# A change to a kernel

A Trainium2 kernel in Tile. Each change is traced through the code before it is run; then its result is given, and at the end why.

## The inputs

From the reference program:

~~~python
D_MODEL = 1024
BATCH = 1
SEQ = 256
DEPTH = 1
DEC_BATCH = 8
DEC_SEQ = 4
PAST_LEN = 1024
PAGE_SIZE = 128
D_PLE = 256
A_GROUPS = 4
A_WIDTH = 128
A_CHUNK = 128
A_DIM = A_GROUPS * A_WIDTH
B_HEADS = 8
B_HEAD_DIM = 64
B_DIM = B_HEADS * B_HEAD_DIM
MOBA_BLOCK = 256
MOBA_TOPK = 3
Q_BLOCK = 64
D_FF = 4 * D_MODEL
IN_DIM = 2 * A_DIM + 3 * B_DIM
EPS = 1e-6
kernel_name = "hymba_gmlp_moba_decode_step"
_drawn_inputs = setup_inputs
def setup_inputs(seed: int = 0) -> dict:
    key = jax.random.key(seed)
    ks = jax.random.split(key, 24)
    n_pages = PAST_LEN // PAGE_SIZE
    n_used = DEC_BATCH * n_pages
    n_pool = n_used + (n_used + 3) // 4
    f32 = jnp.float32
    nrm = lambda k, shp, sc: jax.random.normal(k, shp, f32) * sc
    gain = lambda k, shp: 1.0 + 0.05 * jax.random.normal(k, shp, f32)
    page_table = jax.random.permutation(ks[6], n_pool)[:n_used].reshape(DEC_BATCH, n_pages).astype(jnp.int32)
    return {
        "x_prompt": nrm(ks[0], (BATCH, SEQ, D_MODEL), 1.0),
        "x_sample": nrm(ks[1], (DEC_BATCH, DEC_SEQ, D_MODEL), 1.0),
        "p_prompt": nrm(ks[2], (DEPTH, BATCH, SEQ, D_PLE), 1.0),
        "p_sample": nrm(ks[3], (DEPTH, DEC_BATCH, DEC_SEQ, D_PLE), 1.0),
        "cache_k": nrm(ks[4], (DEPTH, n_pool, PAGE_SIZE, B_HEADS, B_HEAD_DIM), 1.0),
        "cache_v": nrm(ks[5], (DEPTH, n_pool, PAGE_SIZE, B_HEADS, B_HEAD_DIM), 1.0),
        "page_table": page_table,
        "ln1": gain(ks[7], (DEPTH, D_MODEL)),
        "w_in": nrm(ks[8], (DEPTH, D_MODEL, IN_DIM), D_MODEL ** -0.5),
        "a_v_norm": gain(ks[9], (DEPTH, A_GROUPS, A_WIDTH)),
        "a_ws": nrm(ks[10], (DEPTH, A_GROUPS, A_CHUNK, A_CHUNK), A_CHUNK ** -0.5),
        "a_bs": gain(ks[11], (DEPTH, A_GROUPS, A_CHUNK)),
        "q_norm": gain(ks[12], (DEPTH, B_HEAD_DIM)),
        "k_norm": gain(ks[13], (DEPTH, B_HEAD_DIM)),
        "w_out": nrm(ks[14], (DEPTH, A_DIM + B_DIM, D_MODEL), (A_DIM + B_DIM) ** -0.5),
        "ln2": gain(ks[15], (DEPTH, D_MODEL)),
        "w_up": nrm(ks[16], (DEPTH, D_MODEL, D_FF), D_MODEL ** -0.5),
        "w_down": nrm(ks[17], (DEPTH, D_FF, D_MODEL), D_FF ** -0.5),
        "ln3": gain(ks[18], (DEPTH, D_MODEL)),
        "w_ple_gate": nrm(ks[19], (DEPTH, D_MODEL, D_MODEL), D_MODEL ** -0.5),
        "w_ple_proj": nrm(ks[20], (DEPTH, D_PLE, D_MODEL), D_PLE ** -0.5),
        "ple_norm": gain(ks[21], (DEPTH, D_MODEL)),
    }
def setup_inputs(seed=0):
    import zlib
    import numpy as np
    out = dict(_drawn_inputs(seed))
    spreads = {}
    factors = {'a_bs': 2.705, 'q_norm': 8.0, 'ln3': 8.0, 'ple_norm': 3.587}
    for name, (base, spread) in spreads.items():
        noise = np.random.default_rng([zlib.crc32(name.encode()), seed]).standard_normal(out[name].shape)
        drawn = base * np.exp(spread * noise) if base else spread * noise
        out[name] = __import__('jax').numpy.asarray(drawn.astype(out[name].dtype))
    for name, factor in factors.items():
        out[name] = (out[name] * factor).astype(out[name].dtype)
    return out
~~~

## The kernel

This version passes the check below.

~~~python
from contextlib import ExitStack
import concourse.bass as bass
import concourse.tile as tile
from concourse import mybir
from concourse._compat import with_exitstack
F32 = mybir.dt.float32
F32R = mybir.dt.float32r
I32 = mybir.dt.int32
AF = mybir.ActivationFunctionType
OP = mybir.AluOpType
AX = mybir.AxisListType
N = 288
NP = 256
NS = 32
D = 1024
EPS = 1e-6
SCALE = 0.125
NEG = -1e30
NRAW = 4
NHI = 3
NKV = 4
NTMP = 7
NWARM = 10
NPOOL = 80
W_POOL = 32
ORDER = (
    "r w w w l w T w w T w w T w w T w w m w T w w T w T A T S G G T A s G G T w T w A T A w P w T T T T E w w w w E"
).split()
PLE = [4 + i for i, t in enumerate([t for t in ORDER if t in "wE"]) if t == "E"]
@with_exitstack
def tile_decode_step(ctx: ExitStack, tc: tile.TileContext, w, xT, pT, kT, vP, pt, vec, const, aws, abd, abs_,
                     y_o, k_o, vp_o, vs_o, s_o):
    nc = tc.nc
    pe, act, dve, pool, sp = nc.tensor, nc.scalar, nc.vector, nc.gpsimd, nc.sync
    sb = ctx.enter_context(tc.tile_pool(name="sb", bufs=1))
    ps = ctx.enter_context(tc.tile_pool(name="ps", bufs=1, space=bass.MemoryType.PSUM))
    uid = [0]
    def stile(shape, tag, bufs=1, dt=F32):
        uid[0] += 1
        return sb.tile(shape, dt, name=f"{tag}_{uid[0]}", tag=tag, bufs=bufs)
    def ptile(tag, bufs):
        uid[0] += 1
        return ps.tile([128, 512], F32, name=f"{tag}_{uid[0]}", tag=tag, bufs=bufs)
    def mm_ps():
        return ptile("mm", 3)
    def misc_ps():
        return ptile("misc", 3)
    def s_ps():
        return ptile("S", 2)
    def tmp():
        return stile([128, N], "tmp", NTMP)
    pt_sb = stile([1, 64], "pt", dt=I32)
    vec_sb = stile([128, 38], "vec")
    cst = stile([128, 732], "const")
    aws_sb = stile([128, 4, 128], "aws")
    abd_sb = stile([NS, 4, NS], "abd")
    abs_sb = stile([128, 4, 128], "abs")
    ones = stile([128, 128], "ones")
    eps = stile([128, 1], "eps")
    pool.dma_start(pt_sb, pt)
    dve.tensor_scalar(pt_sb, pt_sb, NPOOL - 1, 0, op0=OP.min, op1=OP.max)
    sp.dma_start(vec_sb, vec)
    dve.memset(ones, 1.0)
    dve.memset(eps, EPS)
    first = stile([128, 1], "first")
    act.activation(first, eps, AF.Abs_reciprocal_sqrt)
    heps = stile([128, 1], "heps")
    dve.memset(heps, -0.5 * EPS)
    ln1 = lambda k: vec_sb[:, k:k + 1]
    ln2 = lambda k: vec_sb[:, 8 + k:9 + k]
    ln3 = lambda k: vec_sb[:, 16 + k:17 + k]
    plen = lambda k: vec_sb[:, 24 + k:25 + k]
    avn = lambda k: vec_sb[:, 32 + k:33 + k]
    qng = vec_sb[:, 36:37]
    kng = vec_sb[:, 37:38]
    ident = cst[:, 0:128]
    cmask = cst[:, 128:384]
    blk = cst[:, 384:512]
    omask = cst[:, 512:576]
    hmask = cst[:, 576:584]
    sel = cst[:, 584:600]
    iota = cst[:, 600:604]
    tri = cst[:, 604:732]
    h = stile([128, 8, N], "h")
    early = stile([128, 8 * N], "e")
    Qbd = stile([128, 4 * N], "T6")
    pool.memset(Qbd, 0.0)
    Qb = Qbd[:, :1024].rearrange("p (j b q h) -> p j b q h", j=4, b=8, q=4, h=8)
    NW = w.shape[0]
    raw, hi, lo = {}, {}, {}
    def load_w(c, parts=1):
        raw[c] = stile([128, 1024], "raw", NRAW)
        n = 1024 // parts
        for i in range(parts):
            (pool if 6 <= c < W_POOL else sp).dma_start(raw[c][:, n * i:n * i + n], w[c][:, n * i:n * i + n])
    def split_hi(c, a=0, b=1024):
        if a == 0:
            hi[c] = stile([128, 1024], "hi", NHI, F32R)
        act.activation(hi[c][:, a:b], raw[c][:, a:b], AF.Copy)
    def split_lo(c, a=0, b=1024):
        if a == 0:
            lo[c] = stile([128, 1024], "lo", NHI, F32R)
        dve.tensor_tensor(lo[c][:, a:b], raw[c][:, a:b], hi[c][:, a:b].bitcast(F32), OP.subtract)
    kvt, pages = {}, {}
    def load_page(t, i):
        if i == 0:
            kvt[t] = stile([128, 4096], "kv", NKV)
        g, kind, n = t // 8, (t // 4) % 2, t % 4
        idx = (4 * g + i // 2) * 8 + 2 * n + i % 2
        if idx // 4 not in pages:
            pages[idx // 4] = nc.values_load_multi_w_load_instructions(
                pt_sb[0:1, idx // 4 * 4:idx // 4 * 4 + 4], (sp.engine,), min_val=0, max_val=NPOOL - 1,
                skip_runtime_bounds_check_because="the table is clamped to the pool on the chip")[1]
        src = (vP if kind else kT)[bass.ds(pages[idx // 4][idx % 4], 1)].rearrange("o p f -> p (o f)")
        sp.dma_start(kvt[t][:, 512 * i:512 * (i + 1)], src)
    cur = {"w": 4, "page": 0, "used": 0, "split": 4, "wn": 0, "pe": 0.0}
    def pump():
        while cur["w"] < min(cur["split"] + NRAW, NW):
            load_w(cur["w"])
            cur["w"] += 1
        while cur["page"] < min(8 * (cur["used"] + NKV), 128):
            load_page(*divmod(cur["page"], 8))
            cur["page"] += 1
    pending = []
    def resume(gen):
        r = next(gen, None)
        if r is None:
            return
        if isinstance(r, tuple):
            pending.append([0, 1, cur["pe"] + r[0], gen])
        else:
            pending.append([r, 0 if r else 2, 0.0, gen])
    def due(phase):
        while True:
            q = next((q for q in pending if q[0] == 0 and q[1] == phase and q[2] <= cur["pe"]), None)
            if q is None:
                return
            pending.remove(q)
            resume(q[3])
            if phase == 1:
                due(2)
    def step(unit=None, weights=None):
        if weights is not None:
            cur["wn"] = weights
            while cur["split"] <= weights:
                split_hi(cur["split"])
                split_lo(cur["split"])
                cur["split"] += 1
        ahead = [c for c in range(cur["split"], cur["wn"] + 3) if c in raw]
        for c in ahead:
            split_hi(c)
        for q in pending:
            q[0] = max(q[0] - 1, 0)
        due(0)
        due(1)
        if unit is not None:
            resume(unit)
        for c in ahead:
            split_lo(c)
            cur["split"] = c + 1
        pump()
        due(2)
    def lacks(*names):
        return any(done.get(k, 0) < n for k, n in names)
    def need(*names):
        while lacks(*names):
            assert pending, names
            for q in list(pending):
                if q in pending:
                    pending.remove(q)
                    resume(q[3])
    def drain():
        while pending:
            for q in pending:
                q[2] = 0.0
            step()
    done = {}
    def finish(name):
        done[name] = done.get(name, 0) + 1
    def mm(out, lhsT, rhs, us, **kw):
        pe.matmul(out, lhsT=lhsT, rhs=rhs, **kw)
        cur["pe"] += us
    def tr(out, src, us=0.11):
        pe.transpose(out, src, ident)
        cur["pe"] += us
    def mm3(out, wh, wl, xh, xl, start, stop):
        cur["pe"] += 0.4
        pe.matmul(out, lhsT=wh, rhs=xh, start=start, stop=False)
        pe.matmul(out, lhsT=wh, rhs=xl, start=False, stop=False)
        pe.matmul(out, lhsT=wl, rhs=xh, start=False, stop=stop)
    def split(dh, dl, src, scale=None):
        if scale is None:
            act.activation(dh, src, AF.Copy)
            dve.tensor_tensor(dl, src, dh.bitcast(F32), OP.subtract)
        else:
            act.activation(dh, src, AF.Copy, scale=scale)
            dve.scalar_tensor_tensor(dl, src, scale, dh.bitcast(F32), OP.mult, OP.subtract)
    def stat(src, lhsT):
        p = misc_ps()
        mm(p[:, :N], lhsT, src, 0.49, start=True, stop=True)
        return p[:, :N]
    def rsqrt_act(ss, count):
        y, v, y2 = tmp(), tmp(), tmp()
        act.activation(y, ss, AF.Abs_reciprocal_sqrt, bias=eps, scale=1.0 / count)
        act.activation(v, ss, AF.Identity, bias=heps, scale=-0.5 / count)
        act.activation(y2, y, AF.Square)
        return y, v, y2
    def rsqrt_dve(r, y, v, y2):
        dve.tensor_tensor(v, v, y2, OP.mult)
        dve.scalar_tensor_tensor(r, v, 1.5, y, OP.add, OP.mult)
    def g_rstd(name, acc):
        t = rsqrt_act(stat(acc, ones), D)
        yield 0
        st[name] = stile([128, N], "rs", 2)
        rsqrt_dve(st[name], *t)
    st = {}
    def k8(c, A, B, p=None):
        p = mm_ps() if p is None else p
        for k in range(8):
            s = slice(128 * k, 128 * k + 128)
            mm3(p[:, :N], hi[c][:, s], lo[c][:, s], A[:, k], B[:, k], k == 0, k == 7)
        return p[:, :N]
    def load_x(eng, a, b):
        eng.dma_start(h[:, a:b], xT[:, a:b])
    load_x(act, 0, 1)
    load_w(0, 2)
    load_x(act, 1, 2)
    load_x(act, 2, 4)
    load_x(act, 4, 6)
    load_w(1, 2)
    load_w(2, 2)
    load_w(3, 2)
    load_x(sp, 6, 8)
    sp.dma_start(cst, const)
    Ah = stile([128, 8, N], "Ah", dt=F32R)
    Al = stile([128, 8, N], "Al", dt=F32R)
    sqx = [stile([128, 4, N], "T2"), stile([128, 4, N], "T3")]
    xacc = tmp()
    warm = misc_ps()
    for _ in range(NWARM):
        pe.matmul(warm[:, 0:128], lhsT=ones, rhs=ones, start=True, stop=True)
    qp = [s_ps(), s_ps(), mm_ps(), mm_ps()]
    for c in range(4):
        for i in range(2):
            k = 2 * c + i
            split(Ah[:, k], Al[:, k], h[:, k], ln1(k))
            split_hi(c, 512 * i, 512 * i + 512)
            split_lo(c, 512 * i, 512 * i + 512)
            for j in range(4):
                s = slice(512 * i + 128 * j, 512 * i + 128 * j + 128)
                mm3(qp[j][:, :N], hi[c][:, s], lo[c][:, s], Ah[:, k], Al[:, k], k == 0, k == 7)
        if c % 2:
            act.activation(sqx[c // 2], h[:, 2 * c - 2:2 * c + 2], AF.Square)
    pump()
    dve.tensor_tensor(sqx[0], sqx[0], sqx[1], OP.add)
    dve.tensor_tensor(sqx[0][:, 0:2], sqx[0][:, 0:2], sqx[0][:, 2:4], OP.add)
    dve.tensor_tensor(xacc, sqx[0][:, 0], sqx[0][:, 1], OP.add)
    def load_p():
        t = stile([128, 4 * N], "T5")
        p_sb = t[:, :2 * N].rearrange("p (k n) -> p k n", k=2)
        act.dma_start(p_sb, pT)
        t = stile([128, 4 * N], "T6").bitcast(F32R)
        st["p"] = [t[:, 2 * N * i:2 * N * i + 2 * N].rearrange("p (k n) -> p k n", k=2) for i in range(2)]
        split(*st["p"], p_sb)
    def u_ple(c, i):
        ph, pl = st["p"]
        ps = []
        for j in range(4):
            p = mm_ps() if j % 2 else misc_ps()
            ps.append(p)
            for k in range(2):
                s = slice(512 * k + 128 * j, 512 * k + 128 * j + 128)
                mm3(p[:, :N], hi[c][:, s], lo[c][:, s], ph[:, k], pl[:, k], k == 0, k == 1)
            if j % 2:
                if j == 3:
                    yield 1
                else:
                    due(1)
                if "e" not in st:
                    st["e"] = stile([128, 8, N], "e")
                e = st["e"]
                for jj in (j - 1, j):
                    act.activation(e[:, 4 * i + jj], ps[jj][:, :N], AF.Copy)
    def g_embed():
        acc = stile([128, N], "acc", 1)
        e = st["e"]
        act.activation(acc, e[:, 0], AF.Square)
        for m in range(1, 8):
            yield 1
            q = tmp()
            act.activation(q, e[:, m], AF.Square)
            dve.tensor_tensor(acc, acc, q, OP.add)
        yield (3.0,)
        t = rsqrt_act(stat(acc, ones), D)
        yield 0
        r = stile([128, N], "rs", 2)
        rsqrt_dve(r, *t)
        for m in range(8):
            yield 1
            dve.scalar_tensor_tensor(e[:, m], e[:, m], plen(m), r, OP.mult, OP.mult)
    def in_tile(c, name, tag):
        j = c % 4
        finish("in")
        if j == 0:
            st[name] = stile([128, 4, N], tag)
        return j, st[name][:, j]
    def u_qk(c, name, tag, g):
        p = qp[c][:, :N] if c < 4 else k8(c, Ah, Al, misc_ps() if c == 5 else None)
        yield 1
        j, dst = in_tile(c, name, tag)
        dve.tensor_tensor(dst, p, st["r1"], OP.mult)
        sq = tmp()
        act.activation(sq, dst, AF.Square)
        yield (3.3 if c < 2 else 6.4 if c < 4 else 6,)
        t = rsqrt_act(stat(sq, blk), 64)
        yield 0
        r = tmp()
        rsqrt_dve(r, *t)
        dve.scalar_tensor_tensor(dst, dst, g, r, OP.mult, OP.mult)
        finish(name)
        if name == "q":
            for hh in range(2):
                pp = slice(64 * hh, 64 * hh + 64)
                src = dst[pp, NP:N].rearrange("p (b q) -> p b q", b=8)
                if hh:
                    act.activation(Qb[pp, j, :, :, 2 * j + hh], src, AF.Copy)
                else:
                    dve.tensor_copy(Qb[pp, j, :, :, 2 * j + hh], src)
    def nat(src, dst_p, dst_s):
        p = misc_ps()
        for c in range(2):
            tr(p[:, 128 * c:128 * c + 128], src[:, 128 * c:128 * c + 128])
        tr(p[0:NS, 256:384], src[:, NP:N])
        act.activation(dst_p, p[:, 0:256].rearrange("p (c f) -> p c f", c=2), AF.Copy)
        act.activation(dst_s, p[0:NS, 256:384], AF.Copy)
    vn_p = stile([128, 2, 512], "vnp")
    vn_s = stile([NS, 512], "vns")
    def u_v(c):
        p = k8(c, Ah, Al)
        yield 1
        j, dst = in_tile(c, "v", "T4")
        dve.tensor_tensor(dst, p, st["r1"], OP.mult)
        yield (2.0,)
        f = slice(128 * j, 128 * j + 128)
        nat(dst, vn_p[:, :, f], vn_s[:, f])
        finish("v")
    def u_a(c):
        p = k8(c, Ah, Al)
        yield 1
        j, dst = in_tile(c, "a", "T1")
        dve.tensor_tensor(dst, p, st["r1"], OP.mult)
        act.activation(dst, dst, AF.Gelu_apprx_tanh)
        sq = early[:, 384 * j:384 * j + N]
        act.activation(sq, dst, AF.Square)
        st[f"sq{j}"] = sq
        if j < 3:
            return
        for i in range(2):
            yield (2.5,)
            ts = [rsqrt_act(stat(st[f"sq{j}"], ones), 128) for j in (2 * i, 2 * i + 1)]
            yield 0
            for j in (2 * i, 2 * i + 1):
                r = tmp()
                rsqrt_dve(r, *ts[j % 2])
                dst = st["a"][:, j]
                dve.scalar_tensor_tensor(dst, dst, avn(j), r, OP.mult, OP.mult)
        for j in range(4):
            if j % 2 == 0:
                yield (3.0,)
            t = early[:, 384 * j:384 * j + 384]
            st[f"an{j}"] = t
            nat(st["a"][:, j], t[:, :256].rearrange("p (c f) -> p c f", c=2), t[0:NS, 256:384])
            finish("a")
    def u_u(c):
        p = k8(c, Ah, Al)
        yield 1
        j, dst = in_tile(c, "u", "T5")
        dve.tensor_tensor(dst, p, st["r1"], OP.mult)
        act.activation(dst, dst, AF.Gelu_apprx_tanh)
        finish("u")
    def mix():
        if "m" not in st:
            st["m"] = (stile([128, 8, N], "Ah", dt=F32R), stile([128, 8, N], "Al", dt=F32R))
        return st["m"]
    def u_g(g):
        need(("u", 4), ("a", 4))
        an = st[f"an{g}"]
        p = misc_ps()
        cur["pe"] += 1.0
        for c in range(2):
            pe.matmul(p[:, 128 * c:128 * c + 128], lhsT=an[:, 128 * c:128 * c + 128], rhs=aws_sb[:, g, :],
                      start=True, stop=True)
        pe.matmul(p[:, NP:N], lhsT=an[0:NS, 256:384], rhs=abd_sb[:, g, :], start=True, stop=True)
        yield 1
        Mh, Ml = mix()
        t = tmp()
        dve.tensor_tensor(t[:, :NP].rearrange("p (c t) -> p c t", c=2), p[:, :NP].rearrange("p (c t) -> p c t", c=2),
                          abs_sb[:, g:g + 1, :].to_broadcast([128, 2, 128]), OP.add)
        dve.tensor_tensor(t[:, NP:].rearrange("p (b t) -> p b t", b=8), p[:, NP:N].rearrange("p (b t) -> p b t", b=8),
                          abs_sb[:, g:g + 1, 0:4].to_broadcast([128, 8, 4]), OP.add)
        dve.tensor_tensor(t, t, st["u"][:, g], OP.mult)
        act.activation(Mh[:, g], t, AF.Copy)
        yield 0
        dve.tensor_tensor(Ml[:, g], t, Mh[:, g].bitcast(F32), OP.subtract)
        finish("g")
    def u_A(j):
        qn, kn = st["q"], st["k"]
        need(("q", 4), ("k", 4))
        S = [misc_ps(), misc_ps()]
        for q0, c0, n in ((0, 0, 128), (128, 256, 256)):
            for hh in range(2):
                pp = slice(64 * hh, 64 * hh + 64)
                mm(S[hh][:, c0:c0 + n], qn[pp, j, q0:q0 + 128], kn[pp, j, 0:n], 0.21, start=True, stop=True,
                   tile_position=(64 * hh, 0))
        yield 1
        mx = stile([128, 4], "pmx", 2)
        sm = stile([128, 4], "psm", 2)
        if j % 2:
            P = [early[:, 1536:1920], early[:, 1920:2304]]
        else:
            P = [stile([128, 384], "PP", 2) for _ in range(2)]
        for hh in range(2):
            for i, (a, b) in enumerate(((0, 128), (256, 512))):
                dve.tensor_tensor_reduce(P[hh][:, 128 * i:128 * i + b - a], S[hh][:, a:b], cmask[:, 256 - b + a:], 1.0,
                                         -3e38, OP.add, OP.max, mx[:, 2 * hh + i:2 * hh + i + 1])
        dve.tensor_scalar(mx, mx, -SCALE, None, op0=OP.mult)
        for hh in range(2):
            for i, (a, b) in enumerate(((0, 128), (128, 384))):
                act.activation(P[hh][:, a:b], P[hh][:, a:b], AF.Exp, bias=mx[:, 2 * hh + i:2 * hh + i + 1], scale=SCALE,
                               accum_out=sm[:, 2 * hh + i:2 * hh + i + 1])
        yield 0
        dve.reciprocal(sm, sm)
        for hh in range(2):
            for i, (a, b) in enumerate(((0, 128), (128, 384))):
                dve.tensor_scalar(P[hh][:, a:b], P[hh][:, a:b], sm[:, 2 * hh + i:2 * hh + i + 1], None, op0=OP.mult)
        yield (6.0,)
        PT = [stile([128, 384], "PPT", 4) for _ in range(2)]
        for hh in range(2):
            p = misc_ps()
            for c in range(3):
                tr(p[:, 128 * c:128 * c + 128], P[hh][:, 128 * c:128 * c + 128])
            if hh:
                dve.tensor_copy(PT[hh], p[:, 0:384])
            else:
                act.activation(PT[hh], p[:, 0:384], AF.Copy)
        yield (2.0,)
        while lacks(("v", 4), ("in", 20)):
            yield (1.0,)
        Mh, Ml = mix()
        p = misc_ps()
        for kt, n in ((0, 256), (1, 128)):
            for hh in range(2):
                f = slice(128 * j + 64 * hh, 128 * j + 64 * hh + 64)
                mm(p[64 * hh:64 * hh + 64, 256 - n:256], vn_p[:, kt, f], PT[hh][:, 256 * kt:256 * kt + n], 0.21,
                   start=kt == 0, stop=kt == 1, tile_position=(0, 64 * hh))
        yield 1
        split(Mh[:, 4 + j, :NP], Ml[:, 4 + j, :NP], p[:, 0:256])
        finish("A")
    def u_K(t):
        need(("q", 4))
        g, n = t // 8, t % 4
        kt = kvt[t].rearrange("p (b j c s) -> p b j c s", b=4, j=2, c=4)
        if n % 2 == 0:
            st[f"S{n // 2}"] = s_ps()
        S = st[f"S{n // 2}"]
        c0 = 256 * (n % 2)
        for j in range(4):
            for b in range(4):
                q0 = 256 * j + 128 * g + 32 * b
                pe.matmul(S[32 * b:32 * b + 32, c0:c0 + 256].rearrange("p (j s) -> p j s", j=2),
                          lhsT=Qbd[:, q0:q0 + 32], rhs=kt[:, b, :, j, :],
                          start=j == 0, stop=j == 3, tile_position=(0, 32 * b))
        cur["pe"] += 1.9
        if n == 3:
            need(("k", 4))
            po = misc_ps()
            for j in range(4):
                pe.matmul(po[:, 0:NS], lhsT=Qbd[:, 256 * j + 128 * g:256 * j + 128 * g + 128],
                          rhs=st["k"][:, j, NP:N], start=j == 0, stop=j == 3)
        cur["used"] += 1
        yield 1
        if n == 0:
            st["bs"] = stile([128, 4], "bs", 2)
            st["bm"] = stile([128, 5], "bm", 2)
            st["ow"] = stile([128, NS], "ow", 2)
        bs, bm, ow = st["bs"], st["bm"], st["ow"]
        dve.tensor_reduce(bs[:, n:n + 1], S[:, c0:c0 + 256], AX.X, OP.add)
        dve.tensor_reduce(bm[:, n:n + 1], S[:, c0:c0 + 256], AX.X, OP.max)
        if n < 3:
            return
        S0, S1 = st["S0"], st["S1"]
        dve.tensor_tensor(ow, po[:, 0:NS], omask[:, 32 * g:32 * g + 32], OP.add)
        dve.tensor_reduce(bm[:, 4:5], ow, AX.X, OP.max)
        P = stile([128, 4 * N], "T4" if g else "T5")
        s1 = stile([128, 8], "s1", 2)
        w4 = stile([128, 4], "w4", 2)
        b5 = stile([128, 5], "b5", 2)
        dve.tensor_reduce(s1[:, 0:1], bs, AX.X, OP.min)
        dve.scalar_tensor_tensor(w4, bs, s1[:, 0:1], iota, OP.is_le, OP.mult)
        dve.tensor_reduce(s1[:, 1:2], w4, AX.X, OP.max)
        dve.tensor_scalar(b5[:, 0:4], w4, s1[:, 1:2], NEG, op0=OP.is_equal, op1=OP.mult)
        dve.memset(b5[:, 4:5], 0.0)
        dve.tensor_tensor(bm, bm, b5, OP.add)
        dve.tensor_reduce(s1[:, 2:3], bm, AX.X, OP.max)
        dve.tensor_scalar(b5, b5, s1[:, 2:3], SCALE, op0=OP.subtract, op1=OP.mult)
        sm = stile([128, 5], "sm", 2)
        for n in range(4):
            act.activation(P[:, 256 * n:256 * n + 256], (S0, S1)[n // 2][:, 256 * (n % 2):256 * (n % 2) + 256],
                           AF.Exp, bias=b5[:, n:n + 1], scale=SCALE, accum_out=sm[:, n:n + 1])
        act.activation(P[:, 1024:1056], ow, AF.Exp, bias=b5[:, 4:5], scale=SCALE, accum_out=sm[:, 4:5])
        yield 0
        rs = stile([128, 1], "rsum", 2)
        dve.tensor_reduce(rs, sm, AX.X, OP.add)
        dve.reciprocal(rs, rs)
        st[f"rs{g}"] = rs
        yield (2.5,)
        PT = stile([128, 4 * N], "PT")
        for i in range(2):
            p = misc_ps()
            for c in range(4):
                tr(p[:, 128 * c:128 * c + 128], P[:, 512 * i + 128 * c:512 * i + 128 * c + 128])
            if i:
                dve.tensor_copy(PT[:, 512 * i:512 * i + 512], p)
            else:
                act.activation(PT[:, 512 * i:512 * i + 512], p, AF.Copy)
        p = misc_ps()
        tr(p[0:NS, 0:128], P[:, 1024:1056])
        dve.tensor_copy(PT[0:NS, 1024:1152], p[0:NS, 0:128])
        st[f"PT{g}"] = PT
        finish(f"PT{g}")
    def u_V(t):
        g, n = t // 8, t % 4
        need((f"PT{g}", 1), ("v", 4))
        cur["pe"] += 1.9
        PT, vt = st[f"PT{g}"], kvt[t]
        if n == 0:
            st["O"] = s_ps()
            for b in range(4):
                pe.matmul(st["O"][32 * b:32 * b + 32, :], lhsT=PT[0:NS, 1024 + 32 * b:1056 + 32 * b], rhs=vn_s,
                          start=True, stop=False, tile_position=(0, 32 * b))
        O = st["O"]
        for j in range(2):
            for b in range(4):
                c = 128 * (2 * n + j) + 32 * b
                v0 = 512 * (2 * b + j)
                pe.matmul(O[32 * b:32 * b + 32, :], lhsT=PT[:, c:c + 32], rhs=vt[:, v0:v0 + 512],
                          start=False, stop=n == 3 and j == 1, tile_position=(0, 32 * b))
        cur["used"] += 1
        if n < 3:
            return
        yield 1
        Om = stile([128, 4 * N], "T4")[:, :512]
        dve.scalar_tensor_tensor(Om.rearrange("p (h d) -> p h d", h=8), O.rearrange("p (h d) -> p h d", h=8),
                                 st[f"rs{g}"], hmask[:, :, None].to_broadcast([128, 8, 64]), OP.mult, OP.mult)
        yield (1.6,)
        Mh, Ml = mix()
        p = misc_ps()
        cur["pe"] += 0.9
        for j in range(4):
            pe.matmul(p[:, 16 * j:16 * j + 16], lhsT=Om[:, 128 * j:128 * j + 128], rhs=sel, start=True, stop=True)
        yield 1
        tk = slice(NP + 16 * g, NP + 16 * g + 16)
        split(Mh[:, 4:8, tk], Ml[:, 4:8, tk], p[:, 0:64].rearrange("p (j t) -> p j t", j=4))
        finish("O")
    def u_out(c, half, i):
        need(("g", 4), *((("A", 4), ("O", 2)) if half else ()))
        Mh, Ml = mix()
        P = []
        for jj in range(2):
            p = mm_ps()
            P.append(p)
            for k in range(4):
                s = slice(256 * k + 128 * jj, 256 * k + 128 * jj + 128)
                mm3(p[:, :N], hi[c][:, s], lo[c][:, s], Mh[:, 4 * half + k], Ml[:, 4 * half + k], k == 0, k == 3)
        yield 1
        for jj in range(2):
            m = 2 * i + jj
            dve.tensor_tensor(h[:, m], h[:, m], P[jj][:, :N], OP.add)
            if half:
                if jj == 0:
                    st[f"L{i}"] = stile([128, 4 * N], f"T{i + 1}")
                t = st[f"L{i}"].bitcast(F32R).rearrange("p (k s n) -> p k s n", k=2, s=2)
                residual(m, t[:, jj, 0], t[:, jj, 1], ln2(m))
    def residual(m, dh, dl, g):
        split(dh, dl, h[:, m], g)
        if m == 0:
            st["acc"] = stile([128, N], "acc", 1)
            act.activation(st["acc"], h[:, m], AF.Square)
        else:
            q = tmp()
            act.activation(q, h[:, m], AF.Square)
            dve.tensor_tensor(st["acc"], st["acc"], q, OP.add)
    def mask_aws():
        dve.tensor_tensor(aws_sb, aws_sb, tri[:, None, :].to_broadcast([128, 4, 128]), OP.mult)
        dve.tensor_tensor(abd_sb, abd_sb, tri[0:NS, None, 0:NS].to_broadcast([NS, 4, NS]), OP.mult)
    in_units = (
        lambda c: u_qk(c, "q", "T2", qng), lambda c: u_qk(c, "k", "T3", kng), u_v, u_a, u_u,
    )
    def u_w(c):
        if c in PLE:
            return u_ple(c, PLE.index(c))
        n = c - sum(p < c for p in PLE)
        if n < 20:
            return in_units[n // 4](n)
        return u_out(c, *divmod(n - 20, 4))
    wn, kn, cnt = 4, 0, {"G": 0, "A": 0}
    for op in ORDER:
        if op in "wE":
            step(u_w(wn), wn)
            wn += 1
        elif op == "T":
            step((u_V if (kn // 4) % 2 else u_K)(kn))
            kn += 1
        elif op in "GA":
            step((u_g if op == "G" else u_A)(cnt[op]))
            cnt[op] += 1
        elif op == "-":
            step()
        elif op == "r":
            for _ in g_rstd("r1", xacc):
                pass
            for c in range(4):
                resume(u_w(c))
        elif op == "l":
            for o, t in ((aws_sb, aws), (abd_sb, abd), (abs_sb, abs_.partition_broadcast(128))):
                tc.keep_in_program_order(act.dma_start(o, t))
        elif op == "m":
            mask_aws()
        elif op == "P":
            load_p()
        elif op == "s":
            tc.keep_in_program_order(sp.dma_start(s_o, st["a"][:, :, NP:N]))
        elif op == "S":
            for o, t in ((k_o, st["k"]), (vp_o, vn_p), (vs_o, vn_s)):
                tc.keep_in_program_order(sp.dma_start(o, t))
    hid = []
    for s in range(4):
        t = stile([128, 4096], "kv", NKV)
        hid += [t[:, 2 * N * i:2 * N * i + 2 * N] for i in range(7)]
    for nm in ("T5", "T6"):
        t = stile([128, 4 * N], nm)
        hid += [t[:, 2 * N * i:2 * N * i + 2 * N] for i in range(2)]
    hid = [t.bitcast(F32R).rearrange("p (s n) -> p s n", s=2) for t in hid]
    class Parts:
        def __init__(self, s):
            self.s = s
        def __getitem__(self, ix):
            k = ix[1]
            return st[f"L{k // 2}"].bitcast(F32R).rearrange("p (k s n) -> p k s n", k=2, s=2)[:, k % 2, self.s]
    def u_up(c, m):
        if m == 1:
            yield from ()
        p = k8(c, Parts(0), Parts(1))
        yield 2 if m == 0 else 1
        t, r = tmp(), tmp()
        dve.tensor_tensor(t, p, st["r2"], OP.mult)
        dve.scalar_tensor_tensor(r, t, 0.0, t, OP.max, OP.mult)
        act.activation(hid[m][:, 0], r, AF.Copy)
        yield 0
        dve.tensor_tensor(hid[m][:, 1], r, hid[m][:, 0].bitcast(F32), OP.subtract)
    def rstd_at(us, name):
        yield (us,)
        yield from g_rstd(name, st["acc"])
    def u_dn(c, m, kg):
        if kg == 0:
            st["dp"] = mm_ps()
        p = st["dp"]
        for k in range(8):
            s = slice(128 * k, 128 * k + 128)
            x = hid[8 * kg + k]
            mm3(p[:, :N], hi[c][:, s], lo[c][:, s], x[:, 0], x[:, 1], kg == 0 and k == 0, kg == 3 and k == 7)
        if kg < 3:
            return
        yield 1
        dve.tensor_tensor(h[:, m], h[:, m], p[:, :N], OP.add)
        residual(m, Gh[:, m], Gl[:, m], ln3(m))
    def u_gate(c, m):
        p = k8(c, Gh, Gl)
        yield 2 if m == 0 else 1
        t = tmp()
        for n in (slice(0, N),) if m < 7 else (slice(0, N // 2), slice(N // 2, N)):
            dve.tensor_tensor(t[:, n], p[:, n], st["r3"][:, n], OP.mult)
            act.activation(t[:, n], t[:, n], AF.Sigmoid)
        for n in (slice(0, N),) if m < 7 else (slice(0, N // 2), slice(N // 2, N)):
            dve.tensor_tensor(t[:, n], t[:, n], st["e"][:, m, n], OP.mult)
            dve.tensor_tensor(h[:, m, n], t[:, n], h[:, m, n], OP.add)
            sp.dma_start(y_o[:, m, n], h[:, m, n])
    for m in range(32):
        if m == 1:
            resume(rstd_at(0.0, "r2"))
        if m == 4:
            resume(g_embed())
        step(u_up(wn, m), wn)
        wn += 1
    Gh = stile([128, 8, N], "Ah", dt=F32R)
    Gl = stile([128, 8, N], "Al", dt=F32R)
    for m in range(8):
        for kg in range(4):
            step(u_dn(wn, m, kg), wn)
            wn += 1
    for m in range(8):
        if m == 1:
            resume(rstd_at(0.0, "r3"))
        step(u_gate(wn, m), wn)
        wn += 1
    drain()
    in_order(tc, mybir.EngineType.PE)
    in_order(tc, mybir.EngineType.SP)
def in_order(tc, engine):
    found = [i for i in tc.nc.cur_bb.bb.instructions if i.engine == engine]
    for a, b in zip(found, found[1:]):
        tc.add_manual_dep(b, a.name, mybir.DependencyInfo(mybir.DependencyClass.NoSync, mybir.DependencyReason.DATA),
                          reason="in_order")
def _constants():
    import numpy as np
    c = np.zeros((128, 732), np.float32)
    i = np.arange(128)
    c[:, 0:128] = np.eye(128)
    c[:, 256:384] = np.where(i[None, :] <= i[:, None], 0.0, NEG)
    c[:, 384:512] = (i[:, None] // 64 == i[None, :] // 64)
    b4, q = i // 32, (i % 32) // 8
    for g in range(2):
        key = np.arange(32)
        ok = (key[None, :] // 4 == (4 * g + b4)[:, None]) & (key[None, :] % 4 <= q[:, None])
        c[:, 512 + 32 * g:544 + 32 * g] = np.where(ok, 0.0, NEG)
    c[:, 576:584] = (i[:, None] % 8 == np.arange(8)[None, :])
    c[:, 584:600] = (i[:, None] // 8 == np.arange(16)[None, :])
    c[:, 600:604] = np.arange(1, 5)[None, :]
    c[:, 604:732] = (i[None, :] >= i[:, None])
    return c
def kernel(x_prompt, x_sample, p_prompt, p_sample, cache_k, cache_v, page_table,
           ln1, w_in, a_v_norm, a_ws, a_bs, q_norm, k_norm, w_out,
           ln2, w_up, w_down, ln3, w_ple_gate, w_ple_proj, ple_norm):
    import numpy as np
    import concourse.bacc as _bacc
    from concourse.bass_utils import run_bass_kernel_spmd as _run
    A = lambda a: np.asarray(a)
    x = np.concatenate([A(x_prompt).reshape(NP, D), A(x_sample).reshape(NS, D)])
    p = np.concatenate([A(p_prompt).reshape(NP, 256), A(p_sample).reshape(NS, 256)])
    feat = lambda a: a.T.reshape(-1, 128, N).transpose(1, 0, 2)
    def chunks(m, kt, nf):
        a = A(m)
        a = a.reshape(a.shape[0] // (128 * kt), kt, 128, a.shape[1] // nf, nf)
        return a.transpose(3, 0, 2, 1, 4).reshape(-1, 128, 1024)
    wi = A(w_in)[0]
    cols = [wi[:, s:s + 512] for s in (1024, 1536, 2048, 512, 0)]
    wo = A(w_out)[0]
    head = np.concatenate([chunks(cols[0], 2, 512)] + [chunks(c, 8, 128) for c in cols[1:]] + [chunks(wo[:512], 4, 256), chunks(wo[512:], 4, 256)])
    ple = chunks(A(w_ple_proj)[0], 2, 512)
    for i, c in enumerate(PLE):
        head = np.concatenate([head[:c], ple[i:i + 1], head[c:]])
    wall = np.concatenate(
        [head, chunks(A(w_up)[0], 8, 128), chunks(A(w_down)[0], 8, 128), chunks(A(w_ple_gate)[0], 8, 128)])
    kc = A(cache_k)[0].reshape(NPOOL, 128, 4, 2, 64).transpose(0, 3, 4, 2, 1).reshape(NPOOL, 128, 512)
    vc = A(cache_v)[0].reshape(NPOOL, 128, 512)
    c8 = lambda a: A(a).reshape(-1, 128).T
    vec = np.concatenate([c8(ln1), c8(ln2), c8(ln3), c8(ple_norm), A(a_v_norm)[0].T,
                          np.tile(A(q_norm)[0], 2)[:, None], np.tile(A(k_norm)[0], 2)[:, None]], axis=1)
    ws = A(a_ws)[0]
    aws = ws.transpose(2, 0, 1)
    abd = np.zeros((8, 4, 4, 8, 4), np.float32)
    for b in range(8):
        abd[b, :, :, b, :] = ws[:, :4, :4].transpose(2, 0, 1)
    ins = {
        "w": wall, "xT": feat(x), "pT": feat(p), "kT": kc, "vP": vc,
        "pt": A(page_table).reshape(1, 64), "vec": vec, "const": _constants(),
        "aws": aws, "abd": abd.reshape(NS, 4, NS), "abs": A(a_bs)[0],
    }
    ins = {k: np.ascontiguousarray(v) for k, v in ins.items()}
    outs = {"y_o": (128, 8, N), "k_o": (128, 4, N), "vp_o": (128, 2, 512), "vs_o": (NS, 512), "s_o": (128, 4, NS)}
    nc = _bacc.Bacc("TRN2", target_bir_lowering=False, num_devices=1)
    args = [nc.dram_tensor(k, v.shape, mybir.dt.from_np(v.dtype), kind="ExternalInput").ap() for k, v in ins.items()]
    args += [nc.dram_tensor(k, s, F32, kind="ExternalOutput").ap() for k, s in outs.items()]
    with tile.TileContext(nc) as tc:
        tile_decode_step(tc, *args)
    r = _run(nc, [ins], core_ids=[0]).results[0]
    tok = lambda a: np.ascontiguousarray(np.asarray(a).transpose(2, 1, 0).reshape(a.shape[2], -1))
    y, k, s = (tok(r[n]) for n in ("y_o", "k_o", "s_o"))
    vp = np.ascontiguousarray(np.asarray(r["vp_o"]).transpose(1, 0, 2))
    return (y[:NP].reshape(1, NP, D), y[NP:].reshape(8, 4, D),
            k[:NP].reshape(1, 1, NP, 8, 64), vp.reshape(1, 1, NP, 8, 64),
            k[NP:].reshape(1, 8, 4, 8, 64), np.asarray(r["vs_o"]).reshape(1, 8, 4, 8, 64),
            s.reshape(1, 8, 4, 4, 128))
~~~

## The check

Each version is built for the chip and then run in the instruction-level simulator with its race detector on. The run must end, and the outputs must be finite and agree with the reference within bounds. A version can fail by a data race, a semaphore race, a deadlock, NaN or inf, wrong values, a read of memory that it has not written, or a refusal by the build. The simulator fills memory that was never written with NaN and refuses most reads of bytes that still belong to an earlier tile. Tile gives a tile its slot at its first write; tiles of one tag take their slots in the order in which the code first writes them, while other ready work may be reordered; a deadlock over slots is found when the kernel is built.

## Change 1, to the kernel above

~~~diff
--- before.py
+++ after.py
@@ -20,15 +20,16 @@
 NHI = 3
 NKV = 4
 NTMP = 7
-NWARM = 10
+NWARM = 8
+NV = 38
 NPOOL = 80
 W_POOL = 32
 ORDER = (
-    "r w w w l w T w w T w w T w w T w w m w T w w T w T A T S G G T A s G G T w T w A T A w P w T T T T E w w w w E"
+    "r w w w l w T w w T w w T w A T w A T w A T w m A T w w S T w w T G G T G G s T w T w T w P T w T T E w w w w E"
 ).split()
 PLE = [4 + i for i, t in enumerate([t for t in ORDER if t in "wE"]) if t == "E"]
 @with_exitstack
-def tile_decode_step(ctx: ExitStack, tc: tile.TileContext, w, xT, pT, kT, vP, pt, vec, const, aws, abd, abs_,
+def tile_decode_step(ctx: ExitStack, tc: tile.TileContext, w, xT, pT, kT, vP, pt, const, aws, abd, abs_,
                      y_o, k_o, vp_o, vs_o, s_o):
     nc = tc.nc
     pe, act, dve, pool, sp = nc.tensor, nc.scalar, nc.vector, nc.gpsimd, nc.sync
@@ -50,20 +51,18 @@
     def tmp():
         return stile([128, N], "tmp", NTMP)
     pt_sb = stile([1, 64], "pt", dt=I32)
-    vec_sb = stile([128, 38], "vec")
     cst = stile([128, 732], "const")
     aws_sb = stile([128, 4, 128], "aws")
     abd_sb = stile([NS, 4, NS], "abd")
     abs_sb = stile([128, 4, 128], "abs")
+    gx = stile([128, NV + 8 * N], "h")
+    vec_sb = gx[:, :NV]
+    h = gx[:, NV:].rearrange("p (k n) -> p k n", k=8)
     ones = stile([128, 128], "ones")
     eps = stile([128, 1], "eps")
     pool.dma_start(pt_sb, pt)
-    dve.tensor_scalar(pt_sb, pt_sb, NPOOL - 1, 0, op0=OP.min, op1=OP.max)
-    sp.dma_start(vec_sb, vec)
     dve.memset(ones, 1.0)
     dve.memset(eps, EPS)
-    first = stile([128, 1], "first")
-    act.activation(first, eps, AF.Abs_reciprocal_sqrt)
     heps = stile([128, 1], "heps")
     dve.memset(heps, -0.5 * EPS)
     ln1 = lambda k: vec_sb[:, k:k + 1]
@@ -81,7 +80,6 @@
     sel = cst[:, 584:600]
     iota = cst[:, 600:604]
     tri = cst[:, 604:732]
-    h = stile([128, 8, N], "h")
     early = stile([128, 8 * N], "e")
     Qbd = stile([128, 4 * N], "T6")
     pool.memset(Qbd, 0.0)
@@ -105,13 +103,13 @@
     def load_page(t, i):
         if i == 0:
             kvt[t] = stile([128, 4096], "kv", NKV)
-        g, kind, n = t // 8, (t // 4) % 2, t % 4
+        kind, g, n = t // 8, (t // 4) % 2, t % 4
         idx = (4 * g + i // 2) * 8 + 2 * n + i % 2
-        if idx // 4 not in pages:
-            pages[idx // 4] = nc.values_load_multi_w_load_instructions(
+        if (kind, idx // 4) not in pages:
+            pages[kind, idx // 4] = nc.values_load_multi_w_load_instructions(
                 pt_sb[0:1, idx // 4 * 4:idx // 4 * 4 + 4], (sp.engine,), min_val=0, max_val=NPOOL - 1,
                 skip_runtime_bounds_check_because="the table is clamped to the pool on the chip")[1]
-        src = (vP if kind else kT)[bass.ds(pages[idx // 4][idx % 4], 1)].rearrange("o p f -> p (o f)")
+        src = (vP if kind else kT)[bass.ds(pages[kind, idx // 4][idx % 4], 1)].rearrange("o p f -> p (o f)")
         sp.dma_start(kvt[t][:, 512 * i:512 * (i + 1)], src)
     cur = {"w": 4, "page": 0, "used": 0, "split": 4, "wn": 0, "pe": 0.0}
     def pump():
@@ -221,20 +219,20 @@
             mm3(p[:, :N], hi[c][:, s], lo[c][:, s], A[:, k], B[:, k], k == 0, k == 7)
         return p[:, :N]
     def load_x(eng, a, b):
-        eng.dma_start(h[:, a:b], xT[:, a:b])
-    load_x(act, 0, 1)
+        eng.dma_start(gx[:, NV + N * a:NV + N * b], xT[:, NV + N * a:NV + N * b])
     load_w(0, 2)
+    act.dma_start(gx[:, 0:NV + N], xT[:, 0:NV + N])
     load_x(act, 1, 2)
-    load_x(act, 2, 4)
-    load_x(act, 4, 6)
-    load_w(1, 2)
-    load_w(2, 2)
-    load_w(3, 2)
-    load_x(sp, 6, 8)
+    first = stile([128, 1], "first")
+    act.activation(first, eps, AF.Abs_reciprocal_sqrt)
+    for c in range(1, 4):
+        load_x(sp, 2 * c, 2 * c + 2)
+        load_w(c, 2)
     sp.dma_start(cst, const)
     Ah = stile([128, 8, N], "Ah", dt=F32R)
     Al = stile([128, 8, N], "Al", dt=F32R)
-    sqx = [stile([128, 4, N], "T2"), stile([128, 4, N], "T3")]
+    sqx = [stile([128, 4, N], f"T{2 + i}") for i in range(2)]
+    sq2 = lambda c: sqx[c // 2][:, 2 * (c % 2):2 * (c % 2) + 2]
     xacc = tmp()
     warm = misc_ps()
     for _ in range(NWARM):
@@ -244,16 +242,19 @@
         for i in range(2):
             k = 2 * c + i
             split(Ah[:, k], Al[:, k], h[:, k], ln1(k))
-            split_hi(c, 512 * i, 512 * i + 512)
-            split_lo(c, 512 * i, 512 * i + 512)
+            for a in (0, 256) if k == 0 else (0,):
+                b = a + (256 if k == 0 else 512)
+                split_hi(c, 512 * i + a, 512 * i + b)
+                split_lo(c, 512 * i + a, 512 * i + b)
             for j in range(4):
                 s = slice(512 * i + 128 * j, 512 * i + 128 * j + 128)
                 mm3(qp[j][:, :N], hi[c][:, s], lo[c][:, s], Ah[:, k], Al[:, k], k == 0, k == 7)
-        if c % 2:
-            act.activation(sqx[c // 2], h[:, 2 * c - 2:2 * c + 2], AF.Square)
+        act.activation(sq2(c), h[:, 2 * c:2 * c + 2], AF.Square)
+        if c == 0:
+            dve.tensor_scalar(pt_sb, pt_sb, NPOOL - 1, 0, op0=OP.min, op1=OP.max)
+        else:
+            dve.tensor_tensor(sq2(0), sq2(0), sq2(c), OP.add)
     pump()
-    dve.tensor_tensor(sqx[0], sqx[0], sqx[1], OP.add)
-    dve.tensor_tensor(sqx[0][:, 0:2], sqx[0][:, 0:2], sqx[0][:, 2:4], OP.add)
     dve.tensor_tensor(xacc, sqx[0][:, 0], sqx[0][:, 1], OP.add)
     def load_p():
         t = stile([128, 4 * N], "T5")
@@ -458,7 +459,7 @@
         finish("A")
     def u_K(t):
         need(("q", 4))
-        g, n = t // 8, t % 4
+        g, n = t // 4, t % 4
         kt = kvt[t].rearrange("p (b j c s) -> p b j c s", b=4, j=2, c=4)
         if n % 2 == 0:
             st[f"S{n // 2}"] = s_ps()
@@ -514,6 +515,8 @@
         dve.reciprocal(rs, rs)
         st[f"rs{g}"] = rs
         yield (2.5,)
+        while g and lacks(("V0", 1)):
+            yield (0.5,)
         PT = stile([128, 4 * N], "PT")
         for i in range(2):
             p = misc_ps()
@@ -529,7 +532,7 @@
         st[f"PT{g}"] = PT
         finish(f"PT{g}")
     def u_V(t):
-        g, n = t // 8, t % 4
+        g, n = t // 4 - 2, t % 4
         need((f"PT{g}", 1), ("v", 4))
         cur["pe"] += 1.9
         PT, vt = st[f"PT{g}"], kvt[t]
@@ -548,8 +551,9 @@
         cur["used"] += 1
         if n < 3:
             return
-        yield 1
-        Om = stile([128, 4 * N], "T4")[:, :512]
+        finish(f"V{g}")
+        yield 1
+        Om = stile([128, 4 * N], "T4")[:, :512] if g else early[:, 0:512]
         dve.scalar_tensor_tensor(Om.rearrange("p (h d) -> p h d", h=8), O.rearrange("p (h d) -> p h d", h=8),
                                  st[f"rs{g}"], hmask[:, :, None].to_broadcast([128, 8, 64]), OP.mult, OP.mult)
         yield (1.6,)
@@ -609,7 +613,7 @@
             step(u_w(wn), wn)
             wn += 1
         elif op == "T":
-            step((u_V if (kn // 4) % 2 else u_K)(kn))
+            step((u_V if kn >= 8 else u_K)(kn))
             kn += 1
         elif op in "GA":
             step((u_g if op == "G" else u_A)(cnt[op]))
@@ -762,8 +766,8 @@
     for b in range(8):
         abd[b, :, :, b, :] = ws[:, :4, :4].transpose(2, 0, 1)
     ins = {
-        "w": wall, "xT": feat(x), "pT": feat(p), "kT": kc, "vP": vc,
-        "pt": A(page_table).reshape(1, 64), "vec": vec, "const": _constants(),
+        "w": wall, "xT": np.concatenate([vec, feat(x).reshape(128, -1)], axis=1), "pT": feat(p), "kT": kc, "vP": vc,
+        "pt": A(page_table).reshape(1, 64), "const": _constants(),
         "aws": aws, "abd": abd.reshape(NS, 4, NS), "abs": A(a_bs)[0],
     }
     ins = {k: np.ascontiguousarray(v) for k, v in ins.items()}
~~~

### Trace

1. Diff in order.
 - `NWARM` becomes 8 and `NV = 38` is added. `ORDER` is rewritten: units A move before the last `w` units, and all eight K units precede the V units.
 - `vec` and `h` merge into `gx` (tag "h"). The clamp of `pt_sb` and `first` move later.
 - `load_page` swaps the roles of kind and g, and keys `pages` by (kind, idx // 4).
 - The x loads are redistributed over the act and sp queues.
 - `sqx` gains the `sq2` slices, and the split of k == 0 runs in halves.
 - `u_K` and `u_V` take new g formulas. PT of g = 1 waits on "V0". `Om` of g = 0 goes into `early[:, 0:512]`.
 - The host concatenates vec in front of x.

2. Merged input. `gx` has 38 + 8*288 = 2342 columns, and the host array is 38 + 2304. The act DMA `gx[:, 0:NV + N]` brings vec and x0, and `load_x(act, 1, 2)` brings x1. The sp loop brings 2:4, 4:6 and 6:8. Every column is written once, before `split` reads it. Size is 9368 bytes per partition against 152 + 9216 before, the same.

3. Squares. c=0 writes T2[0:2], c=1 T2[2:4], c=2 T3[0:2], c=3 T3[2:4]. The adds fold c=1..3 into `sq2(0)`, and `xacc` adds its two halves. All eight k are counted. The k == 0 halves run 0:256 and 256:512. `split_hi` allocates only at a == 0 absolute, which is once per c (i = 0). This closes.

4. Clamp order. Is `pt_sb` read before its clamp? Reads come only from `load_page` through `pump()`, after the c loop, and the clamp is at c == 0. Tile orders the pair. `eps` is set by memset before `first` reads it. Closed.

5. ORDER by hand. The `w` units start at 4: w4,5,6; l; w7; T0; w8,9; T1; w10,11; T2; w12; A0; T3; w13; A1; T4; w14; A2; T5; w15; m; A3; T6; w16,17; S; T7; w18,19; T8; G G; T9; G G; s; T10; w20; T11; w21; T12; w22; P; T13; w23; T14; T15; E24; w25..28; E29. That is 16 T, and PLE = [24, 29], so the host layout agrees. Units 16..19 are `u_u`.

6. Pages. K tiles are t = 0..7 with g = t // 4, V tiles 8..15 with g = t // 4 - 2. `load_page` gives kind = t // 8 and g = (t // 4) % 2, consistent. Closed.

7. Tags T4, T5, T6. P of g=0 (T5) is written after T3, its transposes come 2.5 us of PE later, and `u` takes T5 only after w16; the order holds. P of g=1 (T4) follows v's last `nat`. Qbd (T6) is last read at T7, before P. Closed.

8. `early[:, 0:512]` for `Om`. It overlaps an0 and an1, whose reads are emitted in the G units, before T11. The "e" tile is next allocated at E24, later. Closed.

9. PT with one slot. Can K7 wait for ever on "V0"? `finish(f"V{g}")` runs in the T11 unit itself, and `need((f"PT{g}", 1), ("v", 4))` at T12 resumes K7 if it is still pending. Closed at generation time.

10. Units A were moved ahead of w16..w19. The tail of `u_A` reads `while lacks(("v", 4), ("in", 20)): yield (1.0,)`. `finish("in")` is called once per in-unit, and the twentieth comes from `u_u(19)` after its `yield 1`, so in the step of T8. Hence no A unit emits its PV matmuls before T8. Before that loop stands `PT = [stile([128, 384], "PPT", 4) for _ in range(2)]`: four slots, two per unit. Do the first readers come in time?

11. Running the PE clock. A0 emits its scores after w12, its exp and scale in T3, and then yields 6.0. The clock gains 3.2 (w13) + 0.84 (A1) + 1.9 (T4) + 3.2 (w14), so A0's transposes and PPT copies are emitted by the step of A2. A1 likewise by about w15 or A3. Those take PPT slots 1 to 4.
 A2 yields 6.0 at the end of T5. w15 adds 3.2, A3 0.84, T6 1.9, w16 3.2, plus stats. It is due by w16 or w17 and creates PPT tiles 5 and 6.
 A3 yields at the end of T6. w16 and w17 add 6.4, so it is due in `due(1)` of T7 at the latest, before w18 and w19. It creates PPT tiles 7 and 8.
 Does some `need` release A0 sooner? Between them stand only needs on q and k, which are met, and resuming A0 would only yield again while "in" is below 20.

12. What that means on the machine. PPT tiles 5 to 8 can be written only once those of A0 and A1 are released, and their readers are PV matmuls on PE emitted in T8. A2's two transposed blocks lie in `misc_ps()` tiles, and the copies that empty them, `act.activation(PT[hh], ...)` and `dve.tensor_copy(PT[hh], ...)`, wait for PPT slots. So two of the three "misc" slots stay held. A3's first block takes the third, and its copy waits too. A3's second block then has no "misc" slot to write.

13. Could PE pass over those transposes and reach A0's PV matmuls? The kernel ends with `in_order(tc, mybir.EngineType.PE)`, which chains PE instructions in code order; the Trainium skill on TensorE also states that matmuls start and complete in program order. A0's PV also needs a "misc" tile first-written after A3's. The cycle is: A3's transpose → misc slot → A2's copy → PPT slot → A0's PV matmul → PE order behind A3's transpose. In the old order all w4..w19 preceded the first A, so "in" reached 20 before A2's PPT tiles were needed.

14. Weighing. Input packing, page order and the T-tag reuse close. The slot cycle over "PPT" and "misc" follows from program order alone, on every schedule, and is found while the kernel is built, before values could matter. The forecast is a deadlock over slots.

Verdict before the run: it deadlocks (chance of passing: 6 in 100).

### Result

The version deadlocked.

~~~text
DeadlockException: Deadlock detected!
Tile PPT_217_1457 (needed by I-1463, InstActivation from kernel.py::446) is waiting for a slot of tag 'PPT' of pool 'sb' (bufs=4); all of that tag's slots are held by PPT_188_1226, PPT_189_1227, PPT_203_1323, PPT_204_1324.
Tile T5_313_2095 (needed by I-2096, InstDMACopy from kernel.py::262) is waiting for a slot of tag 'T5' of pool 'sb' (bufs=1); all of that tag's slots are held by T5_235_1524.
Tile misc_252_1592 (needed by I-1593, InstMatmult from kernel.py::182) is waiting for a slot of tag 'misc' of pool 'ps' (bufs=3); all of that tag's slots are held by misc_219_1459, misc_220_1464, misc_251_1587.
Tile hi_267_1695 (needed by I-1696, InstActivation from kernel.py::97) is waiting for a slot of tag 'hi' of pool 'sb' (bufs=3); all of that tag's slots are held by hi_216_1453, hi_234_1522, hi_257_1639.
Tile raw_272_1738 (needed by I-1739, InstDMACopy from kernel.py::93) is waiting for a slot of tag 'raw' of pool 'sb' (bufs=4); all of that tag's slots are held by raw_209_1362, raw_233_1520, raw_248_1578, raw_266_1693.
Tile kv_256_1630 (needed by I-1631, InstDMACopy from kernel.py::113) is waiting for a slot of tag 'kv' of pool 'sb' (bufs=4); all of that tag's slots are held by kv_163_1046, kv_179_1153, kv_201_1305, kv_215_1403.
If the tiles on a line above must be live at the same time, raise bufs= for their tag or give some of them another tag.
  line 778, in kernel: with tile.TileContext(nc) as tc:
~~~

## Trying a fix

Steps 10 to 13 of the trace found this fault: PPT_217 belongs to A2, the four holders PPT_188, 189, 203 and 204 belong to A0 and A1, and misc_219, 220 and 251 are the uncopied blocks. The transposes of A2 and A3 must follow releasing PV matmuls.

~~~diff
--- before.py
+++ after.py
@@ -436,4 +436,6 @@
                 dve.tensor_scalar(P[hh][:, a:b], P[hh][:, a:b], sm[:, 2 * hh + i:2 * hh + i + 1], None, op0=OP.mult)
         yield (6.0,)
+        while lacks(("A", j - 1)):
+            yield (1.0,)
         PT = [stile([128, 384], "PPT", 4) for _ in range(2)]
         for hh in range(2):
~~~

A2 waits for one finished A unit and A3 for two, so at most two units hold PPT pairs, which fits four slots; A0 and A1 pass at once. No space is added. A2 and A3 keep their P blocks longer, but no later A unit needs PP or early[:, 1536:], and E24 comes afterwards. PV blocks then share misc with the G units, at most three per step. A second fault in the new ORDER remains the main risk. Chance of passing: 83 in 100.

The patched version passed the check.

The run confirms that the gate before the "PPT" tiles ends the slot cycle with four buffers and the new `ORDER` unchanged, though nothing was run on a chip. The patch cures the fault for the check. It gives up the early transposes of A2 and A3, and counting `finish("A")` waits for a split that comes after the releasing PV matmuls. The forecast's bound of three "misc" blocks per step counts only the PV and G blocks. In the step of the first G, `finish("A")` has been called twice, so A2 and A3 both pass the gate and write four transposed blocks, and the G unit adds a fifth. They take turns in the three slots, since the copies that empty the transposed blocks now wait only for "PPT" slots whose PV matmuls come earlier in PE order.

## Why change 1 failed

The rule is slot holding, from the code and the message: a slot is free only after its tile's last access, here the read by the PV matmuls, so a unit may fill "PPT" tiles ahead of its PV matmuls only while the four slots last. The old `ORDER` protected these lines: all of w4 to w19 came before the first A, so "in" could reach 20 before the third unit's tiles were needed.

On a chip. The build stops while the instructions are being ordered, so no program exists and nothing reaches a chip.

The trace in hindsight. Steps 10 to 13 decided it, and they hold.

The build stopped first, so the failing version never ran the merged input, page order, squares and reuse of `early`. The patched version ran them all together, with the new `ORDER` kept, and no second fault showed. None of these hunks was tested alone.

To carry over. When a reordering moves units ahead of the event that their final reads wait for, count the tiles each unit fills before that wait against `bufs`, and check whether a fixed engine order puts the releasing reads behind an instruction that needs one of those slots.
